# A change to a kernel

A Trainium2 kernel in Tile. Each change is traced through the code before it is run; then its result is given, and at the end why.

## The inputs

From the reference program:

~~~python
D_MODEL = 1024
BATCH = 1
SEQ = 2048
DEPTH = 1
D_INNER = D_MODEL
HEAD_DIM = 64
N_HEADS = D_INNER // HEAD_DIM
N_MIXERS = 2
GRID_W = 64
NA_ROWS = 8
NA_COLS = 16
NA_QBLOCK = 16
NA_KBLOCK = NA_QBLOCK + NA_COLS
DIL_PAIRS = ((128, 1), (512, 4), (2048, 16))
N_DIL_GROUPS = len(DIL_PAIRS)
RMS_EPS = 1e-6
NEG_INF = -1e30
kernel_name = "hybrid_natten_dilated_encoder"
_drawn_inputs = setup_inputs
def setup_inputs(seed: int = 0) -> dict:
    key = jax.random.key(seed)
    ks = jax.random.split(key, 10)
    f32 = jnp.float32
    n_in_a = 4 * D_INNER
    n_in_b = (3 * N_DIL_GROUPS + 1) * D_INNER
    return {
        "x": jax.random.normal(ks[0], (BATCH, SEQ, D_MODEL), f32),
        "norm_0": 1.0 + 0.02 * jax.random.normal(ks[1], (D_MODEL,), f32),
        "w_in_0": jax.random.normal(ks[2], (D_MODEL, n_in_a), f32) * D_MODEL ** -0.5,
        "rpb_0": 0.02 * jax.random.normal(ks[3], (N_HEADS, 2 * NA_ROWS - 1, 2 * NA_COLS - 1), f32),
        "w_out_0": jax.random.normal(ks[4], (D_INNER, D_MODEL), f32) * D_INNER ** -0.5,
        "norm_1": 1.0 + 0.02 * jax.random.normal(ks[5], (D_MODEL,), f32),
        "w_in_1": jax.random.normal(ks[6], (D_MODEL, n_in_b), f32) * D_MODEL ** -0.5,
        "w_out_1": jax.random.normal(ks[7], (D_INNER, D_MODEL), f32) * D_INNER ** -0.5,
        "norm_f": 1.0 + 0.02 * jax.random.normal(ks[8], (D_MODEL,), f32),
    }
def setup_inputs(seed=0):
    import zlib
    import numpy as np
    out = dict(_drawn_inputs(seed))
    spreads = {}
    factors = {'norm_0': 8.0, 'rpb_0': 24.106, 'norm_f': 8.985}
    for name, (base, spread) in spreads.items():
        noise = np.random.default_rng([zlib.crc32(name.encode()), seed]).standard_normal(out[name].shape)
        drawn = base * np.exp(spread * noise) if base else spread * noise
        out[name] = __import__('jax').numpy.asarray(drawn.astype(out[name].dtype))
    for name, factor in factors.items():
        out[name] = (out[name] * factor).astype(out[name].dtype)
    return out
~~~

## The kernel

This version passes the check below. Parts that the changes do not touch are left out, as marked.

~~~python
from contextlib import ExitStack
import numpy as np
import concourse.bass as bass
import concourse.tile as tile
from concourse import mybir
from concourse._compat import with_exitstack
from concourse.masks import make_identity
F32 = mybir.dt.float32
F32R = mybir.dt.float32r
BF16 = mybir.dt.bfloat16
I32 = mybir.dt.int32
AF = mybir.ActivationFunctionType
OP = mybir.AluOpType
PSUM = bass.MemoryType.PSUM
DRAM = bass.MemoryType.DRAM
S, D, H, HD = 2048, 1024, 16, 64
ROWS, GW, KH, KW = 32, 64, 8, 16
NK = D // 128
NU = 4 * D // 256
NP = H // 2
EPS = 1e-6
ROOT = (0.703952253, 2.38924456)
ROOT_K = 2 * (2 * ROOT[0]) ** 2
NF_SCALE = -2 * ROOT[0] * 0.375 * ROOT_K ** 2
NEG = -1e30
RES_BUFS, RES_EARLY = 3, 1
KEY_ROWS = [(0, 11), (4, 19), (12, 27), (20, 32)]
ROW_TYPE = [0, 1, 1, 2]
COL_TYPE = [0, 1, 1, 2]
TYPE_N = [(KEY_ROWS[t][1] - KEY_ROWS[t][0]) * 24 for t in (0, 1, 3)]
TAB_AT = [6 * sum(TYPE_N[:t]) for t in range(4)]
EDGE = 8
KINDS = {"q": 0, "k": 4, "v": 8, "g": 12}
def bias_tables(rpb):
    out = []
    for t in range(3):
        T = (0, 1, 3)[t]
        r0, r1 = KEY_ROWS[T]
        for C in (0, 1, 3):
            half, qr, col, strip, kr, kc = np.ogrid[:2, T * 8:T * 8 + 8, :8, :3, r0:r1, :8]
            qc = C * 16 + half * 8 + col
            kc = C * 16 + half * 8 + (strip - 1) * 8 + kc
            rs = np.clip(qr - KH // 2, 0, ROWS - KH)
            cs = np.clip(qc - KW // 2, 0, GW - KW)
            ok = (kr >= rs) & (kr < rs + KH) & (kc >= cs) & (kc < cs + KW)
            dr = np.clip(kr - qr + KH - 1, 0, 2 * KH - 2)
            dc = np.clip(kc - qc + KW - 1, 0, 2 * KW - 2)
            tab = np.where(ok[None], rpb[:, dr, dc], np.float32(NEG)).reshape(NP, 2, 128, -1)
            out += [tab[:, 0], tab[:, 1]]
    return np.concatenate(out, axis=2)
@with_exitstack
def build(ctx, tc, x, xr, xt, wg, tab, w_out, n0, nf, out):
    nc = tc.nc
    ctx.enter_context(tc.manual_schedule())
    dram = ctx.enter_context(tc.tile_pool(name="dram", bufs=1, space=DRAM))
    qd = [dram.tile([128, S], F32, name=f"qd{p}") for p in range(NP)]
    kd = [dram.tile([128, S], F32, name=f"kd{p}") for p in range(NP)]
    sgd = [dram.tile([128, S], F32, name=f"sgd{p}") for p in range(NP)]
    vd = [dram.tile([4, S, 128], F32, name=f"vd{u}") for u in range(2)]
    ogd = [dram.tile([128, 4, NP, 128], F32, name=f"ogd{T}") for T in range(4)]
    def pool(name, bufs):
        p = ctx.enter_context(tc.tile_pool(name=name, bufs=bufs))
        return lambda shape, dt, nm: p.tile(shape, dt, name=nm, tag=name)
    one = ctx.enter_context(tc.tile_pool(name="one", bufs=1))
# ... lines 65 to 71 left out
    def vh(shape, dt, nm):
        if not vhalf:
            t = vp([128, 1024], dt, nm)
            vhalf.extend((t[:, :512], t[:, 512:]))
        return vhalf.pop(0)
# ... lines 77 to 79 left out
    pt = pool("pt", 1)
    emp = pool("emp", 2)
    ep = pool("ep", 2)
    def sixths():
        t = pt([128, 3072], F32R, "sixths")
        return [t[:, i * 512:i * 512 + 512] for i in range(6)]
# ... lines 86 to 88 left out
    tiny = ctx.enter_context(tc.tile_pool(name="tiny", bufs=6))
    banks = ctx.enter_context(tc.tile_pool(name="banks", bufs=8, space=PSUM))
    def bank(n, name):
        return banks.tile([128, n], F32, name=name, tag="bank")
# ... lines 93 to 95 left out
    for _ in range(8):
        nc.tensor.matmul(zp, z[:, :128], z, start=True, stop=True)
    ident = one.tile([128, 128], F32, name="ident")
    make_identity(nc, ident)
    ones = one.tile([128, 128], F32, name="ones")
    nc.vector.memset(ones, 1.0)
    onesr = one.tile([128, 128], F32R, name="onesr")
    rt = one.tile([128, 16], F32, name="rt")
    rth = one.tile([128, 8], F32, name="rth")
    g0 = one.tile([128, NK], F32, name="g0")
    accs = [one.tile([128, 512], F32, name=f"acc{i}") for i in range(2)]
    nc.scalar.dma_start(g0, n0)
    def rsqrt(y, m, n):
        h = tiny.tile([128, 8], I32, name="h")[:, :n]
        a = tiny.tile([128, 8], F32, name="a")[:, :n]
        nc.vector.tensor_scalar(h, m.bitcast(I32), 1, None, op0=OP.arith_shift_right)
        nc.vector.tensor_scalar(y.bitcast(I32), h, -1, 0x5F3759DF, op0=OP.mult, op1=OP.add)
        for _ in range(3):
            nc.vector.tensor_tensor(a, y, y, OP.mult)
            nc.vector.scalar_tensor_tensor(a, a, -0.5, m, op0=OP.mult, op1=OP.mult)
            nc.vector.scalar_tensor_tensor(y, a, 1.5, y, op0=OP.add, op1=OP.mult)
    hh, hl = {}, {}
    rb = {}
    raws, wh, wl, asked_at = {}, {}, {}, {}
    woh, wol = {}, {}
    def load_item(it):
        kind, a, b = it
        t = raws[it] = raw([128, 512], F32, "raw")
        asked_at[it] = now()
        if kind == "w":
            nc.sync.dma_start(t, wg[a[0], :, 512 * b:512 * b + 512])
        else:
            nc.sync.dma_start(t, w_out[a * 128:(a + 1) * 128, b * 512:(b + 1) * 512])
    def use_item(it):
        kind, a, b = it
# ... lines 131 to 138 left out
        else:
            h, l = xs([128, 512], F32R, "woh"), xs([128, 512], F32R, "wol")
            woh[a, b], wol[a, b] = h, l
            nc.scalar.activation(h, t, AF.Copy)
            nc.vector.tensor_tensor(l, t, h.bitcast(F32), OP.subtract)
    rows = {}
    def square(t, half, tile_):
        c = t // 4
        if c not in rows:
            rows[c] = tiny.tile([128, 8], F32, name="ss")
        i = 2 * (t % 4) + half
        nc.scalar.activation(tile_, tile_, AF.Square, accum_out=rows[c][:, i:i + 1])
    def stats(c):
        ss = rows.pop(c)
        m = tiny.tile([128, 8], F32, name="m")[:, :4]
        nc.vector.tensor_tensor(m, ss[:, 0:8:2], ss[:, 1:8:2], OP.add)
        nc.vector.tensor_scalar(m, m, 1.0 / D, EPS, op0=OP.mult, op1=OP.add)
        rsqrt(rt[:, 4 * c:4 * c + 4], m, 4)
        if c < 2:
            nc.vector.tensor_scalar(rth[:, 4 * c:4 * c + 4], rt[:, 4 * c:4 * c + 4], 0.5, None, op0=OP.mult)
    dgs = {}
    def diagonal(c):
        dg = ev([128, 512], F32, "dg")
        for i in range(4):
            nc.vector.tensor_scalar(dg[:, i * 128:(i + 1) * 128], ident, rt[:, 4 * c + i:4 * c + i + 1], None,
                                    op0=OP.mult)
        dgs[c] = h, l = ev([128, 512], F32R, "dgh"), ev([128, 512], F32R, "dgl")
        nc.scalar.activation(h, dg, AF.Copy)
        nc.vector.tensor_tensor(l, dg, h.bitcast(F32), OP.subtract)
    def spread_rstd(c):
        p = bank(512, "prb")
        h, l = dgs.pop(c)
        nc.tensor.matmul(p, onesr, h, start=True, stop=False)
        nc.tensor.matmul(p, onesr, l, start=False, stop=True)
        rb[c] = rbp([128, 512], F32, "rb")
        if c < 2:
            nc.scalar.activation(lay("k", rb[c]), of("k", p), AF.Copy)
        else:
            nc.scalar.activation(rb[c], p, AF.Copy)
    def reorder_rstd(c):
        t = rbp([128, 512], F32, "rb")
        nc.scalar.activation(t.rearrange("p (s r c) -> p s r c", r=8, c=8),
                             rb[c].rearrange("p (r s c) -> p s r c", s=8, c=8), AF.Copy)
        rb[c] = t
    units_two = [(k, j) for j in range(4) for k in "kqg"]
    attending = [False]
    WV = KINDS["v"] + 2, 1
    items = [("w", (WV[0] + a, 1), b) for b in range(4) for a in range(2)]
    items += [("o", a, b) for b in range(2) for a in range(NK)]
    AHEAD = 5
    clock = [0.0]
    runs = [0]
    def now():
        return clock[0] + 26 * runs[0]
    state = dict(used=0, loaded=0, done=8, event=0.0)
    def may_use(it):
        return it[0] != "o" or state["done"] >= 12 + 4 * it[2]
    def load_ahead():
        while state["loaded"] < min(len(items), state["used"] + AHEAD):
            load_item(items[state["loaded"]])
            state["loaded"] += 1
    def consume(n, asked=False, turn=False):
        for _ in range(n):
            load_ahead()
            if attending[0] and not asked and not turn:
                return
            if state["used"] == len(items) or not may_use(items[state["used"]]):
                return
            if attending[0] and now() - asked_at[items[state["used"]]] < 36 and not asked:
                return
            it = items[state["used"]]
            state["used"] += 1
            use_item(it)
    def need(it):
        while it in items[state["used"]:]:
            before = state["used"]
            consume(1, True)
            assert state["used"] > before, (it, items[state["used"]])
    def of(kind, t):
        return t.rearrange("p (r c s) -> p r s c", c=8, s=8) if kind == "k" else t.rearrange("p (n s) -> p s n", s=8)
    def lay(kind, t):
        return t.rearrange("p (r s c) -> p r s c", s=8, c=8) if kind == "k" else t.rearrange("p (s n) -> p s n", s=8)
    later = []
    def store(key, lag, f):
        n = len(later)
        while n and later[n - 1][0] > clock[0] + lag:
            n -= 1
        later.insert(n, (clock[0] + lag, key, f))
    def due(n):
        clock[0] += n
        while later and later[0][0] <= clock[0]:
            later.pop(0)[2]()
    written = set()
    def must(*keys):
        assert all(k in written for k in keys), keys
        for n in range(len(later) - 1, -1, -1):
            if later[n][1] in keys:
                for _ in range(n + 1):
                    later.pop(0)[2]()
                break
    def evac(kind, hp, c, p, then):
        tmp = ev([128, 512], F32, "tmp")
        nc.vector.tensor_tensor(lay(kind, tmp), of(kind, p), lay(kind, rb[c]), OP.mult)
        then.append(lambda: give(kind, hp, c, tmp))
    def give(kind, hp, c, t, bank_=False):
        while sum(e[1][0] in "kqg" for e in later) > 1:
# ... lines 245 to 247 left out
        to, at = (lambda o: lay(kind, o), of(kind, t)) if bank_ else (lambda o: o, t)
# ... lines 249 to 258 left out
    def evac_v(u, t, p):
        v = ev([128, 512], F32, "v")
        nc.scalar.activation(v, p, AF.Copy, scale=rth[:, t:t + 1] if t < 8 else 0.5)
        dst = vd[u].rearrange("h n d -> n h d")[t * 128:t * 128 + 128]
        written.add(("v", u, t))
        store(("v", u, t), 8, lambda: nc.sync.dma_start(dst, v.rearrange("p (h d) -> p h d", h=4)))
# ... lines 265 to 268 left out
    def seven_products(us, c0, X1, also):
        seq = [(n, P) for n in range(len(us)) for P in order7]
        last = len(us) - 1
        A, F, B, U = {}, {}, {}, {}
        made = [0]
        def load_w(n, f):
            A[n, f] = raw([128, 512], F32, "raw")
            k, j = us[n]
            b = 512 * quarter[f]
            nc.sync.dma_start(A[n, f], wg[KINDS[k] + j, :, b:b + 512])
        def form(n, P):
            src = A[n, uses[P][0]]
            F[n, P] = t = wp([128, 2, 512], F32R, "f")
            split_to(t[:, 0], t[:, 1], src, HD ** -0.5 if us[n][0] == "q" else None)
        def sum_(n, f):
            a, b, o = {"S1": ("A21", "A22", OP.add), "S2": ("S1", "A11", OP.subtract),
                       "S3": ("A11", "A21", OP.subtract), "S4": ("A12", "S2", OP.subtract)}[f]
            A[n, f] = xp([128, 512], F32, "s") if f in ("S1", "S2") else A[n, {"S3": "A21", "S4": "A12"}[f]]
            nc.vector.tensor_tensor(A[n, f], A[n, a], A[n, b], o)
# ... lines 288 to 300 left out
        def keep(n):
            kind = us[n][0]
            U[n, 1] = ep([128, 512], F32, "p1")
            nc.scalar.activation(lay(kind, U[n, 1]), of(kind, B[n, 1]), AF.Copy)
        def add(n, i, P):
            kind = us[n][0]
            U[n, i] = xp([128, 512], F32, "u")
            nc.vector.tensor_tensor(lay(kind, U[n, i]), of(kind, B[n, P]), lay(kind, U[n, 1]), OP.add)
        def out_(n, a, c, P, u, then):
            kind, j = us[n]
            tmp = ev([128, 512], F32, "tmp")
            nc.vector.tensor_tensor(lay(kind, tmp), of(kind, B[n, P]), lay(kind, u), OP.add)
            if c0 == 0:
                nc.gpsimd.tensor_tensor(tmp, tmp, rb[c], OP.mult)
            then.append(lambda: give(kind, 2 * j + a, c, tmp))
# ... lines 316 to 358 left out
    def gain(f, k):
        r = 4 * (int(f[1]) - 1) + k
        return g0[:, r:r + 1]
    def load_x(c0, f, k, to, cols=slice(0, 512)):
        r, c = int(f[1]) - 1, int(f[2]) - 1 + c0
        nc.sync.dma_start(to[:, cols], xt[(4 * r + k) * 128:(4 * r + k + 1) * 128, c * 512 + cols.start:c * 512 + cols.stop])
    def normed(f, c, k, t):
        nc.vector.scalar_tensor_tensor(t, t, gain(f, k), rb[c], op0=OP.mult, op1=OP.mult)
    def split_to(h, l, t, scale):
        if scale is None:
            nc.scalar.activation(h, t, AF.Copy)
            nc.vector.tensor_tensor(l, t, h.bitcast(F32), OP.subtract)
        else:
            nc.scalar.activation(h, t, AF.Copy, scale=scale)
            nc.vector.scalar_tensor_tensor(l, t, scale, h.bitcast(F32), op0=OP.mult, op1=OP.subtract)
    VR, W = {}, {}
    def load_v0(u, a, b, t=None, cols=slice(0, 512), by=nc.sync):
        key = u, a, b
        if key not in VR:
            VR[key] = t or raw([128, 512], F32, "raw")
        o = 512 * b
        by.dma_start(VR[key][:, cols], wg[KINDS["v"] + 2 * u + a, :, o + cols.start:o + cols.stop])
# ... lines 381 to 395 left out
    def values_of(X1, u, ts, ks):
        for t in ts:
            if ks[0] == 0:
                ps[t] = bank(512, "pv")
        for k in ks:
            x = X1["B%d%d" % (k // 4 + 1, ts[0] // 4 % 2 + 1)][k % 4]
            h, l = W[u, k // 2][0][:, k % 2], W[u, k // 2][1][:, k % 2]
            for m, (a, b) in enumerate(((x[0], h), (x[0], l), (x[1], h))):
                for t in ts:
                    o = slice(t % 4 * 128, t % 4 * 128 + 128)
                    nc.tensor.matmul(ps[t], a[:, o], b, start=k == 0 and m == 0, stop=k == NK - 1 and m == 2)
                    due(1)
    def fours(p, n, dt):
        t = p([128, n * 512], dt, "four")
        return [t[:, i * 512:i * 512 + 512] for i in range(n)]
    def places_of(slots):
        for a in slots:
            yield from fours(*a, F32R) if isinstance(a, tuple) else [a]
# ... lines 414 to 416 left out
    def stage_one():
# ... lines 418 to 428 left out
        def load(f, k):
            load_x(0, f, k, land[f][k])
        def split(f, t, k, scale=None):
            if f == "T1":
                X1.setdefault(f, []).append((xs([128, 512], F32R, "h"), xs([128, 512], F32R, "l")))
            elif f[0] == "T":
                X1.setdefault(f, []).append((next(slots), next(slots)))
            split_to(*X1[f][k], t, scale and gain(scale, k))
        rows_in = {}
        def load_rows(*hs):
            for t, j in hs:
                rows_in[t, j] = row_at.pop(0)
                nc.sync.dma_start(rows_in[t, j], xr[t * 128:t * 128 + 128, 512 * j:512 * j + 512])
        def square_rows(*hs):
            for t, j in hs:
                row_at.append(rows_in.pop((t, j)))
                square(t, j, row_at[-1])
# ... lines 446 to 592 left out
        def tile_v(t, *do):
            values_of(X1, 1, (t,), range(NK))
            for f in do:
                f()
        def t4():
            for k in range(4):
                d = land["x21"][k]
                nc.vector.scalar_tensor_tensor(d, d, gain("x21", k), land["x11"][k], op0=OP.mult, op1=OP.subtract)
        def some(f, x, *ks):
            return lambda: [split(f, land[x][k], k) for k in ks]
        def slot(*is_):
            return lambda: [ahead(i, -1) for i in is_]
        def t1(*ks):
            return lambda: [split("T1", land["x12"][k], k, "x11") for k in ks]
        v = lambda t: lambda: evac_v(1, t, ps[t])
        tile_v(4, some("T2", "x11", 0, 1, 2, 3))
        tile_v(5, v(4), t4, slot(-9), some("T3", "x22", 0, 1))
        tile_v(6, v(5), some("T3", "x22", 2, 3), slot(-8, -7))
        tile_v(7, v(6), lambda: diagonal(0), some("T4", "x21", 0), slot(-6))
        tile_v(0, v(7), lambda: spread_rstd(0), some("T4", "x21", 1), lambda: diagonal(1))
        tile_v(1, v(0), lambda: spread_rstd(1), t1(0, 1, 2))
        tile_v(2, v(1), t1(3), some("T4", "x21", 2, 3))
        values_of(X1, 1, (3,), (0, 1))
# ... lines 616 to 626 left out
    def stage_two():
# ... lines 628 to 630 left out
        for k in range(4):
            load_x(2, "x22", k, x22[k])
        slots = {"T2": places_of([(emp, 4)] + [(kp, 2)] * 2),
                 "T3": places_of([(sp, 1)] * 2 + sixth),
                 "T4": places_of([(vh, 1)] * 4 + [(emp, 4)])}
        def also(n, i):
            if then:
# ... lines 638 to 661 left out
        def pair(u, ts, *do):
            for b in range(4):
                values_of(X2, u, ts, (2 * b, 2 * b + 1))
                if b < len(do):
                    do[b]()
        def both(*fs):
            return lambda: [f() for f in fs]
        def block(f, x, *ks):
            def g():
                if f not in X2:
                    X2[f] = [(xs([128, 512], F32R, "h"), xs([128, 512], F32R, "l")) for _ in range(4)]
                for k in ks:
                    normed(f, 3, k, x[k])
                    split_to(*X2[f][k], x[k], None)
            return g
        def w(u, b):
            return lambda: [split_v(u, a, b) for a in range(2)]
        def lw(u, *bs):
            return lambda: [load_v0(u, a, b) for b in bs for a in range(2)]
        def v(u, *ts):
            return lambda: [evac_v(u, t, ps[t]) for t in ts]
        def t123(*ks):
            def g():
                for k in ks:
                    a, b, c = x11[k], x12[k], x22[k]
                    e = nc.gpsimd if k == 3 else nc.vector
                    e.tensor_tensor(c, c, b, OP.subtract)
                    e.tensor_tensor(b, b, a, OP.subtract)
                    e.tensor_tensor(a, a, c, OP.add)
            return g
        def t4(*ks):
            def g():
                for k in ks:
                    nc.gpsimd.tensor_tensor(x21[k], x21[k], x11[k], OP.subtract)
            return g
        def form(f, x, *ks):
            def g():
                for k in ks:
                    h, l = next(slots[f]), next(slots[f])
                    X2.setdefault(f, []).append((h, l))
                    split_to(h, l, x[k], None)
            return g
        def t1(*ks):
            def g():
                for k in ks:
                    split_to(*X2["B12"][k], x12[k], None)
                X2["T1"] = X2["B12"]
            return g
        pair(0, (8, 9), both(w(0, 3), lambda: spread_rstd(3)), block("B12", x12, 0, 1), block("B12", x12, 2, 3),
             block("B22", x22, 0, 1))
        pair(0, (10, 11), both(v(0, 8, 9), block("B22", x22, 2, 3)), both(t123(0), t123(3)), t123(1), t123(2))
        pair(0, (12, 13), v(0, 10, 11), form("T3", x22, 0, 1), both(form("T3", x22, 2, 3), lambda: ahead(-9, -1)),
             form("T2", x11, 0, 1))
        pair(0, (14, 15), both(v(0, 12, 13), form("T2", x11, 2, 3), lambda: ahead(-8, -1)), lambda: ahead(-7, -1),
             both(lambda: ahead(-6, -1), lambda: ahead(-5), t1(0, 1)), both(lambda: ahead(-4), lambda: ahead(-3), lambda: ahead(-2)))
        ahead(-1)
        then = [both(v(0, 14, 15), t1(2, 3)), both(t4(0, 1, 2, 3), form("T4", x21, 0)), form("T4", x21, 1, 2), form("T4", x21, 3)]
        run()
        for k in range(NK):
            for c in (2, 3):
                hh[k, c], hl[k, c] = X2["B%d%d" % (k // 4 + 1, c - 1)][k % 4]
    def values_left():
        for t in range(8, 16):
            c, o = t // 4, slice(t % 4 * 128, t % 4 * 128 + 128)
            p = bank(512, "pv")
            if t == 13:
                late_loads()
                for k in range(RES_EARLY):
                    load_res(*turns_[k])
            for k in range(NK):
                if t >= 14 and ready["loaded"] < 2 and og_ready(ready["loaded"]):
                    more_og()
                if t == 15 and k in (4, 7):
                    split_first(k // 7)
                for a in range(2):
                    need(("w", (WV[0] + a, 1), k // 2))
                h, l = wh[k // 2][:, k % 2], wl[k // 2][:, k % 2]
                for m, (x_, w_) in enumerate(((hh[k, c], h), (hh[k, c], l), (hl[k, c], h))):
                    nc.tensor.matmul(p, x_[:, o], w_, start=k == 0 and m == 0, stop=k == NK - 1 and m == 2)
                    yield 1
            state["event"] = clock[0]
            evac_v(1, t, p)
            state["done"] = t + 1
    KT, VT, QT, EM, SG = {}, {}, {}, {}, {}
# ... lines 746 to 748 left out
    N = len(pairs)
    lastp = {T: p for p, T in order}
    def slot(T, p):
        return 7 if p == lastp[T] else p - (p > lastp[T])
    def load_k(p, T):
        r0, r1 = KEY_ROWS[T]
        must(*[("k", p, c) for c in range(r0 // 8, (r1 + 7) // 8)])
        def keys():
            KT[p, T] = t = kp([128, 1024], F32, "kt")
            n0, n1 = max(r0 * GW - EDGE, 0), min(r1 * GW + EDGE, S)
            a = EDGE - (r0 * GW - n0)
            if r0 == 0:
                nc.gpsimd.memset(t[:, :a], 0.0)
            if r1 == ROWS:
                nc.gpsimd.memset(t[:, a + n1 - n0:a + n1 - n0 + EDGE], 0.0)
            nc.sync.dma_start(t[:, a:a + n1 - n0], kd[p][:, n0:n1])
        return keys
    def load_q(p, T):
        must(("q", p, T))
        def queries():
            QT[p, T] = t = qp([128, 512], F32, "qt")
            nc.sync.dma_start(t, qd[p][:, T * 512:T * 512 + 512])
        return queries
    def load_v(p, T):
        r0, r1 = KEY_ROWS[T]
        must(*[("v", p // 4, t) for t in range(r0 // 2, (r1 + 1) // 2)])
        rows = vd[p // 4][p % 4].rearrange("(k s) d -> k s d", s=8)[8 * r0:8 * r1]
        VT[p, T] = t = vp([128, 1024], F32, "vt").rearrange("p (s d) -> p s d", s=8)
        nc.sync.dma_start(t[:8 * (r1 - r0)], rows)
    def load_sg(p, T):
        must(("g", p, T))
        SG[p, T] = sp([128, 512], F32, "sgt")
        nc.sync.dma_start(SG[p, T], sgd[p][:, T * 512:T * 512 + 512])
    def load_tab(p, T):
        ty = ROW_TYPE[T]
        def table():
            n = TYPE_N[ty]
            t = emp([128, 2160], F32, "em")[:, :6 * n]
            for c in range(6):
                EM[p, T, c // 2, c % 2] = t[:, c * n:c * n + n]
            nc.sync.dma_start(t, tab[p, :, TAB_AT[ty]:TAB_AT[ty] + 6 * n])
        return table
    X, PT, O, ST = {}, {}, {}, {}
    def scores(i, between=None):
        p, T, cs = pairs[i]
        r = KEY_ROWS[T][1] - KEY_ROWS[T][0]
        n = r * 24
        kt, qt = KT[p, T], QT[p, T]
        got = []
        for C in cs:
            pst = [bank(n, f"s{s}") for s in range(2)]
            for h in range(2):
                at = EDGE + (2 * C + h - 1) * 8
                for s in range(2):
                    a = slice(s * 64, s * 64 + 64)
                    keys = kt[a, at:at + r * GW].rearrange("p (r c) -> p r c", c=GW)[:, :, :24]
                    nc.tensor.matmul(pst[s][h * 64:h * 64 + 64], qt[a, C * 128 + h * 64:C * 128 + h * 64 + 64],
                                     keys.rearrange("p r (s c) -> p s r c", c=8), start=True, stop=True)
            got.append((C, pst))
        ST[i] = st = tiny.tile([128, 12], F32, name="st")
        for j, (C, pst) in enumerate(got):
            X[i, C] = [xp([128, 512], F32, f"x{s}")[:, :n] for s in range(2)]
            for s in range(2):
                o = 2 * j + s
                nc.vector.tensor_tensor_reduce(X[i, C][s], pst[s], EM[p, T, COL_TYPE[C], s], -1.0, 1e38,
                                               OP.add, OP.min, st[:, o:o + 1])
            if between and j == 0:
                between()
            for s in range(2):
                o = 2 * j + s
                nc.scalar.activation(X[i, C][s], X[i, C][s], AF.Exp, bias=st[:, o:o + 1], scale=-1.0,
                                     accum_out=st[:, 4 + o:5 + o])
    def normalise(i):
        st = ST.pop(i)
        nc.vector.reciprocal(st[:, 8:12], st[:, 4:8])
        for j, C in enumerate(pairs[i][2]):
            for s in range(2):
                o = 8 + 2 * j + s
                nc.gpsimd.tensor_scalar(X[i, C][s], X[i, C][s], st[:, o:o + 1], 1.0, op0=OP.mult, op1=OP.mult)
    def turns(m):
        p, T = order[m]
        k = 8 * (KEY_ROWS[T][1] - KEY_ROWS[T][0])
        PT[m] = t = pt([128, 3072], F32, "pta")
        to = t.rearrange("p (s j c h q) -> p s j c h q", s=2, j=3, c=4, h=2)
        for j in range(3):
            b = [bank(512, f"ph{h}") for h in range(2)]
            at = [x.rearrange("p (s c q) -> p s c q", s=2, c=4) for x in b]
            cs = [[C for C in range(4) if 0 <= 2 * C + h - 1 + j < 8] for h in range(2)]
            for s in range(2):
                for C in range(4):
                    for h in range(2):
                        if C in cs[h]:
                            q = slice(64 * h, 64 * h + 64)
                            nc.tensor.transpose(at[h][:k, s, C], X[2 * m + C // 2, C][s][q, j * k:j * k + k], ident[q, q])
            for h in range(2):
                c = slice(cs[h][0], cs[h][-1] + 1)
                (nc.vector.tensor_copy if h else lambda o, i_: nc.scalar.activation(o, i_, AF.Copy))(
                    to[:k, :, 2 - j, c, h], at[h][:k, :, c])
    def values(m):
        p, T = order[m]
        k = 8 * (KEY_ROWS[T][1] - KEY_ROWS[T][0])
        o = bank(512, "o")
        vt = VT.pop((p, T))
        t = PT.pop(m).rearrange("p (s b q) -> p s b q", s=2, q=64)
        for C in range(4):
            X.pop((2 * m + C // 2, C))
        for strip in range(8):
            g0, g1 = max(strip - 1, 0), min(strip + 1, 7)
            b = 9 * g0 + 8 * (1 - strip)
            for s in range(2):
                nc.tensor.matmul(o[s * 64:s * 64 + 64, g0 * 64:g1 * 64 + 64].rearrange("d (g q) -> d g q", q=64),
                                 vt[:k, strip, s * 64:s * 64 + 64], t[:k, s, b:b + 9 * (g1 - g0) + 1:9],
                                 start=strip == 0, stop=strip == 7, skip_group_check=True)
        og = ev([128, 512], F32, "og")
        nc.vector.tensor_tensor(og, o, SG.pop((p, T)), OP.mult)
        def keep():
            nc.sync.dma_start(ogd[T][:, :, slot(T, p)], og.rearrange("p (i q) -> p i q", i=4))
            written.add(("og", p, T))
            stored_at[p, T] = clock[0]
        def direct():
            t = lp([128, 512], F32R, "last")
            LAST[T] = h, l = t[:, :256], t[:, 256:]
            nc.scalar.activation(h, og[:, :256], AF.Copy)
            nc.vector.tensor_tensor(l, og[:, :256], h.bitcast(F32), OP.subtract)
        if T in (0, 3) and p == lastp[T]:
            store(("last", T), 2, direct)
        store(("og", p, T), 4, keep)
    late = {}
    def late_loads():
        for j in range(2):
            nc.sync.dma_start(accs[j], bass.AP(tensor=nf.tensor, offset=nf.offset + 512 * j,
                                               ap=[[0, 128], [1, 512]]))
            store(("nf", j), 40, lambda j=j: nc.scalar.activation(accs[j], accs[j], AF.Copy, scale=float(D) ** 0.5 * NF_SCALE))
        late["nf"] = accs
    RES, G, Y = {}, {}, {}
    tiles = S // 128
    def parts(n):
        T, i = divmod(n, 4)
        return NK - 1 if T in (0, 3) and i < 2 else NK
    def og_ready(n):
        T = n // 4
        return all(("og", p, T) in written and clock[0] - stored_at[p, T] >= 12 for p in range(NP)
                   if slot(T, p) < parts(n))
    def whole(n):
        return parts(n) == NK or n // 4 in LAST
    def load_og(n):
        T, i = divmod(n, 4)
        must(*[("og", p, T) for p in range(NP) if slot(T, p) < parts(n)])
        if n == 1:
            G[n] = [ep([128, 4, 128], F32, "ograw") for _ in range(2)]
            for j, t in enumerate(G[n]):
                w = min(4 * j + 4, parts(n)) - 4 * j
                nc.sync.dma_start(t[:, :w], ogd[T][:, i, 4 * j:4 * j + w])
            return
        t = (wp if n else mkp)([128, NK, 128], F32, "ograw")
        G[n] = [t[:, :4], t[:, 4:]]
        nc.sync.dma_start(t[:, :parts(n)], ogd[T][:, i, :parts(n)])
    def load_res(n, j):
        RES[n, j] = rbp([128, 512], F32, "xr")
        nc.sync.dma_start(RES[n, j], x[n * 128:n * 128 + 128, 512 * j:512 * j + 512])
    def split_og(n):
        t = G[n]
        state["event"] = clock[0]
        h, l = wp([128, NK, 128], F32R, "gh"), wp([128, NK, 128], F32R, "gl")
        for j in range(2):
            s = slice(4 * j, min(4 * j + 4, parts(n)))
            r = t[j][:, :s.stop - s.start]
            nc.scalar.activation(h[:, s], r, AF.Copy)
            nc.vector.tensor_tensor(l[:, s], r, h[:, s].bitcast(F32), OP.subtract)
        G[n] = [(h[:, i], l[:, i]) for i in range(parts(n))]
        if parts(n) < NK:
            q = slice(n % 4 * 128, n % 4 * 128 + 128)
            G[n].append((LAST[n // 4][0][:, q], LAST[n // 4][1][:, q]))
    squared = [0]
    def add_rows(n, j, ps):
        xr = RES.pop((n, j))
        state["event"] = clock[0]
        if j == 0:
            Y[n] = [], tiny.tile([128, 8], F32, name="st3")
        y, st = (raw if j else ev)([128, 512], F32, "y"), Y[n][1]
        Y[n][0].append(y)
        if n == tiles - 1:
            cut = [slice(0, 256), slice(256, 512)] if j else [slice(0, 512)]
            for s in cut:
                nc.vector.tensor_tensor(y[:, s], ps[:, s], xr[:, s], OP.add)
            for k, s in enumerate(cut):
                to = st[:, (j if k == 0 else 5):(j if k == 0 else 5) + 1]
                nc.scalar.activation(xr[:, s], y[:, s], AF.Square, scale=0.5 ** 0.5, accum_out=to)
            if j == 0:
                nc.vector.tensor_scalar(st[:, 6:7], st[:, 0:1], 0.5 * D * EPS, None, op0=OP.add)
                nc.scalar.activation(st[:, 7:8], st[:, 6:7], AF.Sqrt)
            else:
                nc.vector.tensor_scalar(st[:, 7:8], st[:, 1:2], st[:, 6:7], None, op0=OP.add)
            w = (raw if j else ev)([128, 512], F32, "yw")
            nc.vector.scalar_tensor_tensor(w, y, 0.5 ** 0.5 / NF_SCALE, late["nf"][j], op0=OP.mult, op1=OP.mult)
            Y[n][0][j] = w
            squared[0] += 1
            return
        nc.vector.tensor_tensor(y, ps, xr, OP.add)
        def square():
            nc.scalar.activation(xr, y, AF.Square, scale=0.5 ** 0.5, accum_out=st[:, j:j + 1])
            squared[0] += 1
        store(("y", n, j), 5, square)
    def finish(n):
        y, st = Y[n]
        h, r, a = st[:, 2:3], st[:, 3:4], st[:, 4:5]
        def root():
            if n == tiles - 1:
                nc.scalar.activation(h, st[:, 5:6], AF.Sqrt, bias=st[:, 7:8], scale=1.0)
                nc.vector.reciprocal(r, h)
                return
            nc.vector.tensor_scalar(h, st[:, 0:1], st[:, 1:2], 0.5 * D * EPS, op0=OP.add, op1=OP.add)
            nc.vector.tensor_scalar(a.bitcast(I32), h.bitcast(I32), 1, None, op0=OP.arith_shift_right)
            nc.vector.tensor_scalar(r.bitcast(I32), a.bitcast(I32), -1, 0x5EDFFFF9, op0=OP.mult, op1=OP.add)
            nc.vector.scalar_tensor_tensor(a, r, h, r, op0=OP.mult, op1=OP.mult)
            nc.vector.scalar_tensor_tensor(r, a, 0.5 * ROOT[1], r, op0=OP.subtract, op1=OP.mult)
            nc.vector.scalar_tensor_tensor(a, r, h, r, op0=OP.mult, op1=OP.mult)
            nc.vector.scalar_tensor_tensor(a, a, 10 / (3 * ROOT_K), a, op0=OP.subtract, op1=OP.mult)
            nc.vector.scalar_tensor_tensor(r, a, 5 / ROOT_K ** 2, r, op0=OP.add, op1=OP.mult)
        def scale():
            if n == tiles - 1:
                nc.scalar.activation(y[0], y[0], AF.Copy, scale=r)
                nc.vector.tensor_scalar(y[1], y[1], r, None, op0=OP.mult)
            else:
                for j in range(2):
                    nc.vector.scalar_tensor_tensor(y[j], y[j], r, late["nf"][j], op0=OP.mult, op1=OP.mult)
        def send():
            for j in range(2):
                (nc.scalar if n == tiles - 1 and j == 0 else nc.sync).dma_start(
                    out[n * 128:n * 128 + 128, 512 * j:512 * j + 512], y[j])
        if ended[0]:
            store(("y", n), 12, root)
            store(("y", n), 24, scale)
            store(("y", n), 44, send)
        else:
            roots.append((clock[0] + 8, n, root, scale, send))
    roots = []
    ended = [False]
    def run_roots():
        while roots and (roots[0][0] <= clock[0] or ended[0]):
            _, n, root, scale, send = roots.pop(0)
            root()
            store(("y", n), 9, scale)
            store(("y", n), 27, send)
    turns_ = [(0, 0), (1, 0), (2, 0), (0, 1), (1, 1), (2, 1)] + [(n, j) for n in range(3, tiles) for j in range(2)]
    place = {}
    for k, (n, j) in enumerate(turns_):
        place.setdefault(n, k)
    ready = dict(loaded=0, split=0, res=RES_EARLY)
    late["loaded_at"] = {}
    def more_og():
        n = ready["loaded"]
        load_og(n)
        late["loaded_at"][n] = now()
        ready["loaded"] += 1
    def split_first(n):
        if ready["split"] == n < ready["loaded"] and whole(n):
            split_og(n)
            ready["split"] += 1
    def split_rows():
        n = ready["split"]
        if n < ready["loaded"] and "turn" in ready and place[n] <= ready["turn"] + 3 and now() - late["loaded_at"][n] >= 40 and whole(n) \
                and sum(1 if len(g) == 2 else 2 for g in G.values()) <= 6:
            split_og(n)
            ready["split"] += 1
            return True
    def outputs():
        loaded_at = late["loaded_at"]
        def more_rows():
            load_res(*turns_[ready["res"]])
            ready["res"] += 1
        def ahead(k, i=0):
            n = ready["loaded"]
            if n < tiles and place[n] <= k + 4 and og_ready(n):
                more_og()
            if ready["res"] < min(squared[0] + RES_BUFS, k + 3, len(turns_)):
                more_rows()
            n = ready["split"]
            ready["turn"] = k
            if ended[0] and n < ready["loaded"] and place[n] <= k + 2 and now() - loaded_at[n] >= 28 and whole(n):
                split_og(n)
                ready["split"] += 1
        for k, (n, j) in enumerate(turns_):
            while n >= ready["loaded"]:
                ahead(k)
                if n >= ready["loaded"]:
                    yield None
            while n >= ready["split"]:
                while not whole(ready["split"]):
                    yield None
                split_og(ready["split"])
                ready["split"] += 1
            p = bank(512, "po")
            who = {slot(n // 4, q): q for q in range(NP)}
            for i in range(NK):
                gh, gl = G[n][i]
                q = who[i]
                while (q, j) not in woh:
                    consume(1, True)
                if k < 6 and i % 2 == 0:
                    consume(1)
                nc.tensor.matmul(p, gh, woh[q, j], start=(i == 0), stop=False)
                yield 1
                nc.tensor.matmul(p, gl, woh[q, j], start=False, stop=False)
                yield 1
                nc.tensor.matmul(p, gh, wol[q, j], start=False, stop=(i == NK - 1))
                yield 1
                ahead(k, i)
            while k >= ready["res"]:
                more_rows()
            add_rows(n, j, p)
            if j == 1:
                del G[n]
                finish(n)
    cycles = len(order)
    early, end_of_it = 16, 24
    amount = [early] * 10
    first = 14
    amount[0] -= first / 2
    amount[1] += first
    calm_debt = 6
    amount += [(192 + 546 - sum(amount) - first - end_of_it) / (cycles - 10)] * (cycles - 10) + [end_of_it]
    fill = values_left()
    outs = outputs()
    credit = [0.0]
    alive = [True]
    def feed(n, calm=0):
        credit[0] += n
        while credit[0] > 0 or credit[0] > -calm_debt and clock[0] - state["event"] < calm:
            if alive[0]:
                got = next(fill, None)
                if got is None:
                    alive[0] = False
                    continue
            else:
                got = next(outs, None)
                if got is None:
                    due(max(credit[0], 0.0))
                    credit[0] = min(credit[0], 0.0)
                    return
            credit[0] -= got
            due(got)
    def later_loads(fs, lag, step):
        for k, f in enumerate(fs):
            store(("load",), lag + k * step, f)
    def all_loads():
        while any(e[1][0] == "load" for e in later):
            later.pop(0)[2]()
    def begin(m):
        all_loads()
        if m >= 1:
            later_loads([lambda: load_sg(*order[m - 1])], 1, 0)
        if m < cycles:
            later_loads([lambda: load_v(*order[m])], 4, 0)
        if m + 1 < cycles:
            p, T = order[m + 1]
            later_loads([load_tab(p, T)], 12, 0)
            later_loads([load_k(p, T)], 14, 0)
    def middle(m):
        if m + 1 < cycles:
            later_loads([load_q(*order[m + 1])], 1, 0)
    stage_one()
    stage_two()
    attending[0] = True
    for m in range(cycles + 1):
        a = amount[m] - 10
        begin(m)
        feed(10)
        if m:
            normalise(2 * m - 1)
        middle(m)
        if m:
            for k in range(4):
                if not split_rows():
                    consume(1 + (m == 1 and k < 3), turn=True)
                feed(a * (0.17, 0.17, 0.17, 0.19)[k])
                if k == 1:
                    run_roots()
        else:
            feed(a * 0.7)
        feed(a * 0.3, 8)
        if m:
            turns(m - 1)
        if m == cycles:
            all_loads()
            feed(6)
        else:
            scores(2 * m)
            if m == 0:
                for _ in range(2):
                    consume(1, turn=True)
                    feed(first / 2)
            scores(2 * m + 1, lambda: normalise(2 * m))
        if m:
            values(m - 1)
        runs[0] += 1
    ended[0] = True
    store(("roots",), 8, run_roots)
    while next(outs, 0) != 0:
        due(1)
    due(1e9)
def kernel(**inputs):
    import concourse.bacc as _bacc
    from concourse.bass_utils import run_bass_kernel_spmd as _run
    x = np.asarray(inputs["x"]).reshape(S, D)
    xp = x.reshape(4, 8, 8, 8, D).transpose(0, 2, 1, 3, 4).reshape(S, D)
    xc = x.reshape(ROWS, 8, 8, D).transpose(0, 2, 1, 3).reshape(S, D)
    w = np.asarray(inputs["w_in_0"]).reshape(NK, 128, NU, 256).transpose(2, 1, 0, 3)
    wg = np.array([w[u] if KINDS["v"] <= u < KINDS["g"] else w[u].reshape(128, NK, 2, 128).transpose(0, 2, 1, 3).reshape(128, NK, 256)
                   for u in range(NU)]).reshape(NU, 128, 2 * D)
    arrays = {
        "x": np.ascontiguousarray(xp),
        "xr": np.ascontiguousarray(xc),
        "xt": np.ascontiguousarray(xc.T),
        "wg": np.ascontiguousarray(wg),
        "tab": np.ascontiguousarray(bias_tables(np.asarray(inputs["rpb_0"]))),
        "w_out": np.ascontiguousarray(np.asarray(inputs["w_out_0"])),
        "n0": np.ascontiguousarray(np.asarray(inputs["norm_0"]).reshape(NK, 128).T),
        "nf": np.ascontiguousarray(np.asarray(inputs["norm_f"])),
    }
    nc = _bacc.Bacc("TRN2", target_bir_lowering=False, num_devices=1, dynamic_dma_scratch_size=2048)
    args = [nc.dram_tensor(f"in_{n}_dram", a.shape, mybir.dt.from_np(a.dtype), kind="ExternalInput").ap()
            for n, a in arrays.items()]
    args.append(nc.dram_tensor("out_0_dram", (S, D), F32, kind="ExternalOutput").ap())
# ... lines 1173 to 1175 left out
    y = r.results[0]["out_0_dram"].reshape(4, 8, 8, 8, D).transpose(0, 2, 1, 3, 4)
    return np.ascontiguousarray(y).reshape(1, S, D)
~~~

## The check

Each version is built for the chip and then run in the instruction-level simulator with its race detector on. The run must end, and the outputs must be finite and agree with the reference within bounds. A version can fail by a data race, a semaphore race, a deadlock, NaN or inf, wrong values, a read of memory that it has not written, or a refusal by the build. The simulator fills memory that was never written with NaN and refuses most reads of bytes that still belong to an earlier tile. Tile gives a tile its slot at its first write; tiles of one tag take their slots in the order in which the code first writes them, while other ready work may be reordered; a deadlock over slots is found when the kernel is built. The race detector takes semaphore waits and drains, with what follows from them, as order. Queue order serves between TensorE's matmuls and transposes, except in the row-tile case below; on another engine it does not order a compute instruction's write after an earlier compute instruction's read, whatever the distance. It also counts as data races, when nothing orders them, two engines on one PSUM bank and 32-partition quadrant, reads included; two matmuls from different row tiles of one tiling mode into one bank and quadrant; and two Pool instructions in which different Q7 cores both read or both write the same 16 partitions, the cores being counted from each operand's start partition. A wait on an engine's compute instruction covers its earlier compute instructions. Most reads of SBUF or PSUM bytes last written under another tensor's name are refused, padding included.

## Change 1, to the kernel above

~~~diff
--- before.py
+++ after.py
@@ -19,16 +19,13 @@
 NU = 4 * D // 256
 NP = H // 2
 EPS = 1e-6
-ROOT = (0.703952253, 2.38924456)
-ROOT_K = 2 * (2 * ROOT[0]) ** 2
-NF_SCALE = -2 * ROOT[0] * 0.375 * ROOT_K ** 2
 NEG = -1e30
 RES_BUFS, RES_EARLY = 3, 1
 KEY_ROWS = [(0, 11), (4, 19), (12, 27), (20, 32)]
 ROW_TYPE = [0, 1, 1, 2]
-COL_TYPE = [0, 1, 1, 2]
+BLOCKS = [(0, 7), (1, 4), (2, 5), (3, 6)]
 TYPE_N = [(KEY_ROWS[t][1] - KEY_ROWS[t][0]) * 24 for t in (0, 1, 3)]
-TAB_AT = [6 * sum(TYPE_N[:t]) for t in range(4)]
+TAB_AT = [4 * sum(TYPE_N[:t]) for t in range(4)]
 EDGE = 8
 KINDS = {"q": 0, "k": 4, "v": 8, "g": 12}
 def bias_tables(rpb):
@@ -36,10 +33,11 @@
     for t in range(3):
         T = (0, 1, 3)[t]
         r0, r1 = KEY_ROWS[T]
-        for C in (0, 1, 3):
+        for C in (0, 1):
             half, qr, col, strip, kr, kc = np.ogrid[:2, T * 8:T * 8 + 8, :8, :3, r0:r1, :8]
-            qc = C * 16 + half * 8 + col
-            kc = C * 16 + half * 8 + (strip - 1) * 8 + kc
+            block = np.array(BLOCKS[C])[half]
+            qc = block * 8 + col
+            kc = (block + strip - 1) * 8 + kc
             rs = np.clip(qr - KH // 2, 0, ROWS - KH)
             cs = np.clip(qc - KW // 2, 0, GW - KW)
             ok = (kr >= rs) & (kr < rs + KH) & (kc >= cs) & (kc < cs + KW)
@@ -783,10 +781,10 @@
         ty = ROW_TYPE[T]
         def table():
             n = TYPE_N[ty]
-            t = emp([128, 2160], F32, "em")[:, :6 * n]
-            for c in range(6):
+            t = emp([128, 1440], F32, "em")[:, :4 * n]
+            for c in range(4):
                 EM[p, T, c // 2, c % 2] = t[:, c * n:c * n + n]
-            nc.sync.dma_start(t, tab[p, :, TAB_AT[ty]:TAB_AT[ty] + 6 * n])
+            nc.sync.dma_start(t, tab[p, :, TAB_AT[ty]:TAB_AT[ty] + 4 * n])
         return table
     X, PT, O, ST = {}, {}, {}, {}
     def scores(i, between=None):
@@ -798,11 +796,12 @@
         for C in cs:
             pst = [bank(n, f"s{s}") for s in range(2)]
             for h in range(2):
-                at = EDGE + (2 * C + h - 1) * 8
+                b = BLOCKS[C][h]
+                at = EDGE + (b - 1) * 8
                 for s in range(2):
                     a = slice(s * 64, s * 64 + 64)
                     keys = kt[a, at:at + r * GW].rearrange("p (r c) -> p r c", c=GW)[:, :, :24]
-                    nc.tensor.matmul(pst[s][h * 64:h * 64 + 64], qt[a, C * 128 + h * 64:C * 128 + h * 64 + 64],
+                    nc.tensor.matmul(pst[s][h * 64:h * 64 + 64], qt[a, b * 64:b * 64 + 64],
                                      keys.rearrange("p r (s c) -> p s r c", c=8), start=True, stop=True)
             got.append((C, pst))
         ST[i] = st = tiny.tile([128, 12], F32, name="st")
@@ -810,7 +809,7 @@
             X[i, C] = [xp([128, 512], F32, f"x{s}")[:, :n] for s in range(2)]
             for s in range(2):
                 o = 2 * j + s
-                nc.vector.tensor_tensor_reduce(X[i, C][s], pst[s], EM[p, T, COL_TYPE[C], s], -1.0, 1e38,
+                nc.vector.tensor_tensor_reduce(X[i, C][s], pst[s], EM[p, T, int(C > 0), s], -1.0, 1e38,
                                                OP.add, OP.min, st[:, o:o + 1])
             if between and j == 0:
                 between()
@@ -829,21 +828,21 @@
         p, T = order[m]
         k = 8 * (KEY_ROWS[T][1] - KEY_ROWS[T][0])
         PT[m] = t = pt([128, 3072], F32, "pta")
-        to = t.rearrange("p (s j c h q) -> p s j c h q", s=2, j=3, c=4, h=2)
+        to = t.rearrange("p (s j h c q) -> p s j h c q", s=2, j=3, c=4, h=2)
         for j in range(3):
             b = [bank(512, f"ph{h}") for h in range(2)]
             at = [x.rearrange("p (s c q) -> p s c q", s=2, c=4) for x in b]
-            cs = [[C for C in range(4) if 0 <= 2 * C + h - 1 + j < 8] for h in range(2)]
+            cs = [[c for c in range(4) if 0 <= 4 * h + c - 1 + j < 8] for h in range(2)]
             for s in range(2):
                 for C in range(4):
-                    for h in range(2):
-                        if C in cs[h]:
+                    for h, g in enumerate(BLOCKS[C]):
+                        if g % 4 in cs[h]:
                             q = slice(64 * h, 64 * h + 64)
-                            nc.tensor.transpose(at[h][:k, s, C], X[2 * m + C // 2, C][s][q, j * k:j * k + k], ident[q, q])
+                            nc.tensor.transpose(at[h][:k, s, g % 4], X[2 * m + C // 2, C][s][q, j * k:j * k + k], ident[q, q])
             for h in range(2):
                 c = slice(cs[h][0], cs[h][-1] + 1)
                 (nc.vector.tensor_copy if h else lambda o, i_: nc.scalar.activation(o, i_, AF.Copy))(
-                    to[:k, :, 2 - j, c, h], at[h][:k, :, c])
+                    to[:k, :, 2 - j, h, c], at[h][:k, :, c])
     def values(m):
         p, T = order[m]
         k = 8 * (KEY_ROWS[T][1] - KEY_ROWS[T][0])
@@ -870,7 +869,7 @@
             LAST[T] = h, l = t[:, :256], t[:, 256:]
             nc.scalar.activation(h, og[:, :256], AF.Copy)
             nc.vector.tensor_tensor(l, og[:, :256], h.bitcast(F32), OP.subtract)
-        if T in (0, 3) and p == lastp[T]:
+        if p == lastp[T]:
             store(("last", T), 2, direct)
         store(("og", p, T), 4, keep)
     late = {}
@@ -878,13 +877,13 @@
         for j in range(2):
             nc.sync.dma_start(accs[j], bass.AP(tensor=nf.tensor, offset=nf.offset + 512 * j,
                                                ap=[[0, 128], [1, 512]]))
-            store(("nf", j), 40, lambda j=j: nc.scalar.activation(accs[j], accs[j], AF.Copy, scale=float(D) ** 0.5 * NF_SCALE))
+            store(("nf", j), 40, lambda j=j: nc.scalar.activation(accs[j], accs[j], AF.Copy, scale=(0.5 * D) ** 0.5))
         late["nf"] = accs
     RES, G, Y = {}, {}, {}
     tiles = S // 128
     def parts(n):
         T, i = divmod(n, 4)
-        return NK - 1 if T in (0, 3) and i < 2 else NK
+        return NK - 1 if i < 2 else NK
     def og_ready(n):
         T = n // 4
         return all(("og", p, T) in written and clock[0] - stored_at[p, T] >= 12 for p in range(NP)
@@ -936,11 +935,10 @@
                 nc.scalar.activation(xr[:, s], y[:, s], AF.Square, scale=0.5 ** 0.5, accum_out=to)
             if j == 0:
                 nc.vector.tensor_scalar(st[:, 6:7], st[:, 0:1], 0.5 * D * EPS, None, op0=OP.add)
-                nc.scalar.activation(st[:, 7:8], st[:, 6:7], AF.Sqrt)
             else:
                 nc.vector.tensor_scalar(st[:, 7:8], st[:, 1:2], st[:, 6:7], None, op0=OP.add)
             w = (raw if j else ev)([128, 512], F32, "yw")
-            nc.vector.scalar_tensor_tensor(w, y, 0.5 ** 0.5 / NF_SCALE, late["nf"][j], op0=OP.mult, op1=OP.mult)
+            nc.vector.tensor_tensor(w, y, late["nf"][j], OP.mult)
             Y[n][0][j] = w
             squared[0] += 1
             return
@@ -954,17 +952,11 @@
         h, r, a = st[:, 2:3], st[:, 3:4], st[:, 4:5]
         def root():
             if n == tiles - 1:
-                nc.scalar.activation(h, st[:, 5:6], AF.Sqrt, bias=st[:, 7:8], scale=1.0)
-                nc.vector.reciprocal(r, h)
-                return
-            nc.vector.tensor_scalar(h, st[:, 0:1], st[:, 1:2], 0.5 * D * EPS, op0=OP.add, op1=OP.add)
-            nc.vector.tensor_scalar(a.bitcast(I32), h.bitcast(I32), 1, None, op0=OP.arith_shift_right)
-            nc.vector.tensor_scalar(r.bitcast(I32), a.bitcast(I32), -1, 0x5EDFFFF9, op0=OP.mult, op1=OP.add)
-            nc.vector.scalar_tensor_tensor(a, r, h, r, op0=OP.mult, op1=OP.mult)
-            nc.vector.scalar_tensor_tensor(r, a, 0.5 * ROOT[1], r, op0=OP.subtract, op1=OP.mult)
-            nc.vector.scalar_tensor_tensor(a, r, h, r, op0=OP.mult, op1=OP.mult)
-            nc.vector.scalar_tensor_tensor(a, a, 10 / (3 * ROOT_K), a, op0=OP.subtract, op1=OP.mult)
-            nc.vector.scalar_tensor_tensor(r, a, 5 / ROOT_K ** 2, r, op0=OP.add, op1=OP.mult)
+                nc.scalar.activation(h, st[:, 5:6], AF.Ln, bias=st[:, 7:8], scale=1.0)
+            else:
+                nc.vector.tensor_scalar(a, st[:, 0:1], st[:, 1:2], 0.5 * D * EPS, op0=OP.add, op1=OP.add)
+                nc.scalar.activation(h, a, AF.Ln)
+            nc.scalar.activation(r, h, AF.Exp, scale=-0.5)
         def scale():
             if n == tiles - 1:
                 nc.scalar.activation(y[0], y[0], AF.Copy, scale=r)
@@ -988,8 +980,8 @@
         while roots and (roots[0][0] <= clock[0] or ended[0]):
             _, n, root, scale, send = roots.pop(0)
             root()
-            store(("y", n), 9, scale)
-            store(("y", n), 27, send)
+            store(("y", n), 6, scale)
+            store(("y", n), 24, send)
     turns_ = [(0, 0), (1, 0), (2, 0), (0, 1), (1, 1), (2, 1)] + [(n, j) for n in range(3, tiles) for j in range(2)]
     place = {}
     for k, (n, j) in enumerate(turns_):
@@ -1066,7 +1058,7 @@
     first = 14
     amount[0] -= first / 2
     amount[1] += first
-    calm_debt = 6
+    calm_debt = 4
     amount += [(192 + 546 - sum(amount) - first - end_of_it) / (cycles - 10)] * (cycles - 10) + [end_of_it]
     fill = values_left()
     outs = outputs()
@@ -1110,20 +1102,20 @@
     stage_one()
     stage_two()
     attending[0] = True
+    nc.scalar.preload_act_table_set("natural_log_exp_and_others")
     for m in range(cycles + 1):
         a = amount[m] - 10
         begin(m)
         feed(10)
         if m:
             normalise(2 * m - 1)
+        run_roots()
         middle(m)
         if m:
             for k in range(4):
                 if not split_rows():
                     consume(1 + (m == 1 and k < 3), turn=True)
                 feed(a * (0.17, 0.17, 0.17, 0.19)[k])
-                if k == 1:
-                    run_roots()
         else:
             feed(a * 0.7)
         feed(a * 0.3, 8)
~~~

### Trace

1. Hunks in order.
- `ROOT`, `ROOT_K`, `NF_SCALE`, `COL_TYPE` go. `BLOCKS = [(0, 7), (1, 4), (2, 5), (3, 6)]` arrives; `TAB_AT` uses 4 tables per row type.
- `bias_tables`: two column types, built from `BLOCKS[0]` and `BLOCKS[1]`.
- `load_tab`: tag `emp` tile [128, 1440], 4 tables.
- `scores`: query block and key offset from `BLOCKS`; table index `int(C > 0)`; banks `pst`.
- `turns`: `pta` (tag `pt`) laid out `s j h c q`; banks `ph0`, `ph1`; new `cs`.
- `values`: `direct` (pool `lp`, `LAST`) now runs for every T.
- `late_loads`: scale on `accs` becomes `(0.5 * D) ** 0.5`.
- `parts`: 7 for `i < 2` of every T (`ogd`, `G`).
- `add_rows`: the `Sqrt` into `st[:, 7:8]` goes; `w = y * nf`.
- `root`: `Ln` and `Exp` on ScalarE, columns 2, 3, 4 of `st3`.
- `run_roots` lags 6 and 24; `calm_debt` 4; a table preload; `run_roots()` moves behind `normalise`.

2. Tables. `TYPE_N` is [264, 360, 288], so `TAB_AT` is [0, 1056, 2496, 3648]. `bias_tables` appends 2 × 2 arrays per row type, 4n columns, in the order C, head, which `EM[p, T, c // 2, c % 2]` follows. The widest is 4 × 360 = 1440, the tile width. `block` has shape (2,1,1,1,1,1) and broadcasts as `half` did.
Is one table right for C = 1, 2, 3? Blocks 1 to 6 have query columns 8 to 55, so `qc - 8` lies in 0 to 47 and the clip to [0, 48] never acts. The window is then shift-invariant: `kc - qc` is `(strip - 1) * 8 + kc - col` for each such block. Blocks 0 and 7 clip, and both sit in type 0. For block 7, `cs` is 48 and strip 2 has columns 64 to 71, masked by `kc < cs + KW`. For block 0, strip 0 has columns below 0, masked by `kc >= cs`. The tables agree with the blocks.

3. `scores`. The old pairing used block 2C + h, query columns `(2C + h) * 64`; the new one uses `b * 64` and `at = EDGE + (b - 1) * 8`, the same functions of the block. b = 0 gives `at` 0; b = 7 gives `at` 56, the former extremes. For T = 1 the slice ends at 56 + 960 = 1016, inside 1024. For T = 3, b = 7, the last read is 56 + 11 × 64 + 23 = 783; the DMA fills 0 to 775 and the memset 776 to 783. The bank `pst[s]` takes only row tile `s`, with the two `h` in different quadrants.

4. `turns`. Every pair has its h = 0 block in 0 to 3 and its h = 1 block in 4 to 7, so g = 4h + g % 4: (0, 7) gives c = 0 and 3, (1, 4) gives 1 and 0, (2, 5) gives 2 and 1, (3, 6) gives 3 and 2. Each c is written once per h and s. At j = 0, `cs` is [[1,2,3],[0,1,2,3]]; at j = 1 all; at j = 2, [[0,1,2,3],[0,1,2]]. The copies read `at[h][:k, :, c]` over exactly those c, all written. Bank `b[h]` receives only row tile h, and has one reader engine.
Does `values` read the right block? The index within s is (2 − j) × 8 + 4h + c = (2 − j) × 8 + g. `values` reads `9 * g + 8 * (1 - strip)`, with j = strip − g + 1, so (2 − j) × 8 + g = 9g + 8(1 − strip). Strip 0 reads indices 8 and 17, blocks 0 (j = 1) and 1 (j = 0). Strip 7 reads 6 and 15, blocks 6 (j = 2) and 7 (j = 1). The unwritten indices 16 and 7 are never met. The softmax statistics stay per partition of `X`, so the pairing does not disturb them.

5. `parts` and `LAST`. For n with i < 2, `load_og` loads slots 0 to 6 and `split_og` appends `LAST[T]` columns `n % 4 * 128`, within the 256 columns that `direct` writes. `slot` puts `lastp[T]` at 7, and `who` maps 7 back to the same weight rows. At n = 4 and 5, `t[:, :7]` is loaded and `r` reads 4 and 3 slots. `whole(n)` holds the split until `direct` has been traced, and all three callers test it. In `outputs`, `yield None` makes `feed` call `due`, which fires `direct`.
Can the extra `lp` tiles lock the slots? Four tiles are now taken, not two. `LAST[T]` is last read by the matmuls of tile 4T + 1. If `lp` has one slot, `direct` for T + 1 waits for those matmuls, and it locks if they in turn depend on work behind it. The definitions of `lp` and `order` are left out. The printed lines show that `direct` for T + 1 follows the last `values` of that T, and the feed per cycle drives the outputs forward in between; no printed line shows a cycle. This stays a possible build deadlock, not a shown one.

6. Final norm, tiles 0 to 14. `Square` with scale √0.5 sums 0.5 y², so `a` = 0.5(Σy² + D·EPS) = 0.5 D (mean + EPS), positive. `r` = exp(−0.5 ln a) = a^−0.5. `nf` carries √(0.5 D), so y·r·nf gives y · norm_f / √(mean + EPS), as required. Columns 0 and 1 are written by `square`, stored with lag 5; `root` runs at `clock + 8` or later. Is `square` for j = 1 traced first? `due` pops every entry at or before the clock, and `roots[0][0] <= clock[0]` implies that lag 5 has passed. After the loop the `("roots",)` entry has lag 8, later than any pending square, and the ended path uses lag 12.

7. Tile 15. At j = 0, `st[:, 6:7]` = column 0 + 0.5 D·EPS; at j = 1, `st[:, 7:8]` = column 1 + column 6, written on VectorE before `root` reads it as bias. The removed `Sqrt` wrote a value into column 7 that j = 1 overwrote, so nothing read it. `Ln` takes column 5 plus bias, the full sum. `w = y * nf` and `scale` by `r` give the formula of step 6. Both inputs of the new `tensor_tensor` are SBUF tiles from partition 0.

8. New ScalarE work. The chain is VectorE `a`, ScalarE `h`, ScalarE `r`, VectorE `scale`, all on one tile, and Tile generates the semaphores for these read-after-write edges, the same-engine one included. The Trainium skill, page "ScalarE: Activation LUTs", lists `Ln` and `Exp` and names `natural_log_exp_and_others` as holding both, and warns that exp is off by up to 165 ULP, about 2e-5 relative; the bounds of the check are not printed. With y of moderate size, a is some hundreds or more, far from overflow. `preload_act_table_set` touches no tile; on that builder call the Trainium skill does not say.

9. Timing constants. `scale` (lag 6) precedes `send` (lag 24) in `later`. `calm_debt` and the earlier `run_roots` shift the trace order only. The `("nf", j)` scaling fires 40 ticks after t = 13, long before the first `scale`. `emp` keeps its size, since `(emp, 4)` takes 2048 columns; no pool grows in the printed lines.

10. Weighing. No printed line shows a fault. The riskiest new access is the read of `pta` in `values` after the relabelled transposes, closed by `to[:k, :, 2 - j, h, c]` matching `9 * g0 + 8 * (1 - strip)`. The residual risks rank as a slot deadlock on `lp` or from the shifted schedule, then the precision of `Ln` and `Exp`, then the preload call. The forecast is a pass.

Verdict before the run: it passes the check (chance of passing: 72 in 100).

### Result

The version passed the check.

## Why change 1 passed

A near version failed with a data race:

~~~text
PsumBankConflict: PSUM bank conflict (core 0): PE WRITE(ph1_5227) and the earlier PE WRITE(ph1_5227) both use PSUM bank 2, partitions 0-31, and nothing orders them: the earlier instruction is PE instruction #2689 and engine PE is only synchronized with PE instructions through #2651. PSUM collision: two Tensor Engine matmuls from different row tiles (stationary operands at SBUF partitions 64 and 0, tiling mode 64x128) write the same PSUM bank quadrant (partitions 0-87 and 0-87) without ordering. The PE array runs different row tiles of one tiling mode concurrently; on trn2 this is NRT error 1004 (PSUM_COLLISION) at 4 or more fp32 columns per matmul and silently wrong sums at 1-2 columns.
[cut]
~~~

From that version to this one:

~~~diff
--- before.py
+++ after.py
@@ -24,5 +24,5 @@
 KEY_ROWS = [(0, 11), (4, 19), (12, 27), (20, 32)]
 ROW_TYPE = [0, 1, 1, 2]
-BLOCKS = [(0, 7), (1, 2), (3, 4), (5, 6)]
+BLOCKS = [(0, 7), (1, 4), (2, 5), (3, 6)]
 TYPE_N = [(KEY_ROWS[t][1] - KEY_ROWS[t][0]) * 24 for t in (0, 1, 3)]
 TAB_AT = [4 * sum(TYPE_N[:t]) for t in range(4)]
@@ -829,19 +829,19 @@
         k = 8 * (KEY_ROWS[T][1] - KEY_ROWS[T][0])
         PT[m] = t = pt([128, 3072], F32, "pta")
-        to = t.rearrange("p (s j c h q) -> p s j c h q", s=2, j=3, c=4, h=2)
+        to = t.rearrange("p (s j h c q) -> p s j h c q", s=2, j=3, c=4, h=2)
         for j in range(3):
             b = [bank(512, f"ph{h}") for h in range(2)]
             at = [x.rearrange("p (s c q) -> p s c q", s=2, c=4) for x in b]
-            cs = [[C for C in range(4) if 0 <= 2 * C + h - 1 + j < 8] for h in range(2)]
+            cs = [[c for c in range(4) if 0 <= 4 * h + c - 1 + j < 8] for h in range(2)]
             for s in range(2):
                 for C in range(4):
                     for h, g in enumerate(BLOCKS[C]):
-                        if g // 2 in cs[g % 2]:
+                        if g % 4 in cs[h]:
                             q = slice(64 * h, 64 * h + 64)
-                            nc.tensor.transpose(at[g % 2][:k, s, g // 2], X[2 * m + C // 2, C][s][q, j * k:j * k + k], ident[q, q])
+                            nc.tensor.transpose(at[h][:k, s, g % 4], X[2 * m + C // 2, C][s][q, j * k:j * k + k], ident[q, q])
             for h in range(2):
                 c = slice(cs[h][0], cs[h][-1] + 1)
                 (nc.vector.tensor_copy if h else lambda o, i_: nc.scalar.activation(o, i_, AF.Copy))(
-                    to[:k, :, 2 - j, c, h], at[h][:k, :, c])
+                    to[:k, :, 2 - j, h, c], at[h][:k, :, c])
     def values(m):
         p, T = order[m]
~~~

The change passes because each PSUM bank in `turns` is fed by one row tile only. The transposes read `X[...][s][q, ...]` and `ident[q, q]` with `q = slice(64 * h, 64 * h + 64)`, so h fixes the row tile, and they write `at[h]`, so h also fixes the bank. `BLOCKS = [(0, 7), (1, 4), (2, 5), (3, 6)]` makes that possible: half 0 holds blocks 0 to 3, half 1 holds 4 to 7, and `g % 4` gives four distinct columns per bank. The kernel before the change was protected the same way, by `at[h]`.

The near version chose the bank by `g % 2`. With pairs (0, 7), (1, 2), `ph1` took block 7 from partition 64 and then block 1 from partition 0. That matches the message's "SBUF partitions 64 and 0" on `ph1_5227`; the message names no blocks, so this pair is likely. Partitions 0-87 are k = 8 × 11 = 88.

The rule is on the Trainium skill's page "PSUM — Partial Sum Buffer": different row tiles may not use one bank at once, and software must order them. The message agrees. The pass settles nothing about the chip (not run).

The trace in hindsight. The forecast was right. Step 4 decided it: "Bank `b[h]` receives only row tile h", together with the mapping g = 4h + g % 4 and the index match with `values`. Step 9 is wrong that "`emp` keeps its size": the tag takes the size of its largest tile, and in the printed lines that falls from 2160 columns to the 2048 of `(emp, 4)`, a harmless shrink. Step 5 counts three callers of `split_og`; the code calls it in four places (`split_first`, `split_rows`, and `outputs` both in its `ahead` and in its main loop), and all four test `whole`. Neither slip touches the forecast. Step 10 named the read of `pta` as the riskiest access; the near version shows the sharper risk was the transposes' bank choice, closed in step 4. Step 5 rested on the left-out `lp` and `order`; step 8 on unprinted bounds and the unknown preload call; step 9's "long before the first `scale`" was not counted. The pass settles the slot deadlock and the preload call at the build and, in the simulator, the `Ln` and `Exp` precision.

To carry over. When a change regroups blocks that are transposed or multiplied from different partition halves, list for each PSUM bank the start partitions of the operands that write it. Two row tiles of one tiling mode writing one bank and quadrant need a wait or an explicit drain between them; separate banks, as here, avoid that need.
